# A change to a kernel

A Trainium2 kernel in Tile. Each change is traced through the code before it is run; then its result is given, and at the end why.

## The inputs

From the reference program:

~~~python
D_MODEL = 1024
BATCH = 1
SEQ = 1024
DEPTH = 1
SSM_HEADDIM = 64
SSM_HEADS = 16
SSM_INNER = SSM_HEADS * SSM_HEADDIM
SSM_GROUPS = 2
SSM_HPG = SSM_HEADS // SSM_GROUPS
SSM_STATE = 64
CONV_K = 4
CHUNK = 128
CONV_DIM = SSM_INNER + 2 * SSM_GROUPS * SSM_STATE
ATT_HEADS = 8
ATT_HEADDIM = 128
ATT_INNER = ATT_HEADS * ATT_HEADDIM
Q_BLOCK = 128
N_BRANCHES = 2
EPS = 1e-6
IN_SPLITS = (SSM_INNER, CONV_DIM, SSM_HEADS, ATT_INNER, ATT_INNER, ATT_INNER, ATT_INNER, ATT_HEADS, N_BRANCHES * D_MODEL)
IN_COLS = int(sum(IN_SPLITS))
CHUNK_2 = 64
D_MIX = D_MODEL
HEAD_DIM = 64
ATT_WIDTH = 3 * D_MIX // 8
ATT_HEADS_2 = ATT_WIDTH // HEAD_DIM
ATT_PAST_CHUNKS = 8
ATT_BAND = (ATT_PAST_CHUNKS + 1) * CHUNK_2
REL_CLIP = 128
ML_WIDTH = 3 * D_MIX // 8
ML_HEADS = ML_WIDTH // HEAD_DIM
CONV_WIDTH = 4
GLA_WIDTH = D_MIX - ATT_WIDTH - ML_WIDTH
GLA_HEADS = 4
GLA_DV = GLA_WIDTH // GLA_HEADS
GLA_DK = GLA_DV // 2
GLA_KW = GLA_HEADS * GLA_DK
GLA_RANK = 16
GLA_TAU = 16.0
def setup_inputs(seed=0):
    out = dict(first_inputs(seed))
    for name, value in second_inputs(seed + 1).items():
        if name != "x":
            out[name + "_2"] = value
    return out
def setup_inputs(seed=0):
    import zlib
    import numpy as np
    out = dict(_drawn_inputs(seed))
    spreads = {}
    factors = {'b_ada': 6.868,
     'norm_w': 3.819,
     'conv_b': 8.0,
     'd_skip': 129.427,
     'ssm_norm_w': 5.922,
     'b_gate': 21.34,
     'b_alpha_2': 4.986,
     'rel_bias_2': 8.0,
     'ml_norm_g_2': 3.247}
    for name, (base, spread) in spreads.items():
        noise = np.random.default_rng([zlib.crc32(name.encode()), seed]).standard_normal(out[name].shape)
        drawn = base * np.exp(spread * noise) if base else spread * noise
        out[name] = __import__('jax').numpy.asarray(drawn.astype(out[name].dtype))
    for name, factor in factors.items():
        out[name] = (out[name] * factor).astype(out[name].dtype)
    return out
~~~

## The kernel

This version passes the check below. Parts that the changes do not touch are left out, as marked.

~~~python
from contextlib import ExitStack
import concourse.bass as bass
import concourse.tile as tile
from concourse import mybir
from concourse.masks import make_identity
from concourse._compat import with_exitstack
F32 = mybir.dt.float32
F32R = mybir.dt.float32r
I32 = mybir.dt.int32
RSQ, RSA, RSF = 0x5F1FFFF9 - 2 ** 31, 2.38924456, 0.703952253
RSC = 3.0 / 8 * RSF ** 5
AF = mybir.ActivationFunctionType
ALU = mybir.AluOpType
# ... lines 14 to 21 stand in the diff
BP = 2
# ... lines 23 to 30 stand in the diff
T = 1024
D = 1024
KT = D // P
NT = T // P
EPS = 1e-6
NEG = -1e30
def chain(*gens):
    for g in gens:
        yield from g
def blend(ch, fill, rho):
    tc = tf = 0.0
    ch, fill = iter(ch), iter(fill)
    live = [True, True]
    while any(live):
        i = 1 if live[1] and (not live[0] or tf < tc * rho) else 0
        try:
            d = next((ch, fill)[i]) or 0.0
        except StopIteration:
            live[i] = False
            continue
        if i:
            tf += d
        else:
            tc += d
        yield d
def run_all(g):
    for _ in g:
        pass
# ... lines 59 to 65 left out
):
    nc = tc.nc
    V, A, G, PE, SP = nc.vector, nc.scalar, nc.gpsimd, nc.tensor, nc.sync
    cst = ctx.enter_context(tc.tile_pool(name="cst", bufs=1))
# ... lines 70 to 79 left out
        return dr.tile(list(shape), F32, name=name)
    def acc():
        return ps_a.tile([P, 512], F32, tag="acc", name="acc")
    def psb():
        return ps_b.tile([P, 512], F32, tag="psb", name="psb")
    idf = cst.tile([P, P], F32, name="idf")
# ... lines 86 to 92 left out
    G.affine_select(out=tri_u, in_=ones, pattern=[[1, P]], compare_op=ALU.is_ge, fill=0.0,
                    base=0, channel_multiplier=-1)
    G.affine_select(out=sel, in_=ones, pattern=[[0, P]], compare_op=ALU.is_ge, fill=0.0,
                    base=-(P - 1), channel_multiplier=1)
# ... lines 97 to 106 left out
    at = {}
    o = 0
    for nm, ap in names:
        at[nm] = (o, ap.shape[0])
        o += ap.shape[0]
    def load_cols(pool, dst, parts):
        n = sum(ap.shape[0] for ap in parts)
        rows = pool.tile([n, P], F32, tag="rows", name="rows", bufs=2)
# ... lines 115 to 119 left out
        pt = psb()
        PE.transpose(pt[:, :n], rows, idf[:n, :n])
        V.tensor_copy(out=dst, in_=pt[:, :n])
# ... lines 123 to 143 left out
        A.activation(out=aexp, in_=aexp, func=AF.Exp)
# ... lines 145 to 151 left out
        (lo_eng or V).tensor_tensor(out=lo, in0=src, in1=tsum(hi), op=ALU.subtract)
    def rsqrt(dst, src, scale):
        V.tensor_scalar(out=dst, in0=src, scalar1=scale, scalar2=EPS, op0=ALU.mult, op1=ALU.add)
        G.tensor_tensor(out=dst, in0=dst, in1=mhalf[:, :src.shape[-1]], op=ALU.pow)
    def w_view(W):
        return W.rearrange("(k p) n -> p k n", p=P)
    def wload(W, segs):
        n = sum(s[1] for s in segs)
        res = []
# ... lines 161 to 205 left out
    with tc.tile_pool(name="p0", bufs=1) as p0:
# ... lines 207 to 211 left out
        def x_tile(t):
            xt = stg[1][:, t, :]
            SP.dma_start(out=xt, in_=x[0, t * P:t * P + P, :])
            sq = p0.tile([P, D], F32, tag="sq", name="sq", bufs=1)
# ... lines 216 to 282 left out
        V.tensor_scalar(out=ch, in0=col("c"), scalar1=0.5, scalar2=None, op0=ALU.mult)
        A.activation(out=cs_, in_=ch, func=AF.Tanh)
        V.scalar_tensor_tensor(out=cs_, in0=cs_, scalar=1.0, in1=ch, op0=ALU.add, op1=ALU.mult)
# ... lines 286 to 329 left out
    with tc.tile_pool(name="sc1", bufs=1) as sc:
# ... lines 331 to 341 left out
        V.tensor_scalar(out=cwh, in0=cols1[:, at["conv_b"][0]:at["conv_b"][0] + 50], scalar1=0.5, scalar2=None,
                        op0=ALU.mult)
# ... lines 344 to 354 left out
        def conv_tile(w, ci, tile_i, dst):
# ... lines 356 to 360 left out
            A.activation(out=dst, in_=raw[:, 4:], func=AF.Identity, scale=cwh[:, 10 + 30 + tile_i:10 + 31 + tile_i],
                         bias=cwh[:, tile_i:tile_i + 1])
# ... lines 363 to 456 left out
            S = sc.tile([P, 256], F32, tag="S", name="S", bufs=2)
# ... lines 458 to 464 left out
            def turn(cc):
                pts[cc] = psb()
                for i in range(2):
                    PE.transpose(pts[cc][:, i * P:i * P + P], xs[2 * j + i][:, cc * P:cc * P + P], idf)
# ... lines 469 to 471 left out
                L = sc.tile([P, 4, P], F32, tag="L", name="L", bufs=3)
# ... lines 473 to 585 left out
        pt = psb()
# ... lines 587 to 590 left out
        pt = psb()
        PE.transpose(pt[0:NT, :P], r8, idf)
        r8T = sc.tile([NT, P], F32, name="r8T")
        V.tensor_copy(out=r8T, in_=pt[0:NT, :P])
# ... lines 595 to 603 left out
    V.tensor_scalar(out=bgh, in0=col("b_gate"), scalar1=0.5, scalar2=None, op0=ALU.mult)
# ... lines 605 to 618 left out
    with tc.tile_pool(name="sc2", bufs=1, reuse_waits="tile") as sc:
# ... lines 620 to 647 left out
            vh = sc.tile([P, NT, P], F32R, tag="vh", name="vh", bufs=2)
            vl = sc.tile([P, NT, P], F32R, tag="vl", name="vl", bufs=2)
# ... lines 650 to 655 left out
        def fox_chain(h):
# ... lines 657 to 666 left out
                W = sc.tile([P, T], F32, tag="W", name="W", bufs=3)
# ... lines 668 to 671 left out
                mx = sc.tile([P, 4], F32, tag="mx", name="mx", bufs=4)
# ... lines 673 to 691 left out
            def value(jq):
                op_ = psb()
                oo = op_[:, :256]
                nk = 2 * jq + 2
                pp = {}
                def turn(kp):
                    last = kp == nk // 2 - 1
                    pt = psb()
                    for u in range(2):
                        kb = 2 * kp + u
                        for i in range(2):
                            if last and u == 1 and i == 0:
                                continue
                            PE.transpose(pt[:, u * 256 + i * P:u * 256 + i * P + P],
                                         rows[2 * jq + i][:, kb * P:kb * P + P], idf)
                    ph = sc.tile([P, 512], F32R, tag="ph", name="ph", bufs=2)
                    pl = sc.tile([P, 512], F32R, tag="pl", name="pl", bufs=2)
                    if last:
                        for r in (slice(0, 256), slice(384, 512)):
                            split(pt[:, r], ph[:, r], pl[:, r])
                    else:
                        split(pt, ph, pl)
                    pp[kp] = ph, pl
                def product(kp):
                    last = kp == nk // 2 - 1
                    ph, pl = pp[kp]
                    for u in range(2):
                        kb = 2 * kp + u
                        lo_ = P if (last and u == 1) else 0
                        r = slice(u * 256 + lo_, u * 256 + 256)
                        od = oo[:, lo_:]
                        PE.matmul(od, lhsT=vh[:, kb, :], rhs=ph[:, r], start=kb == 0, stop=False)
                        PE.matmul(od, lhsT=vh[:, kb, :], rhs=pl[:, r], start=False, stop=False)
                        PE.matmul(od, lhsT=vl[:, kb, :], rhs=ph[:, r], start=False, stop=kb == nk - 1)
                for kp in range(nk // 2 + 1):
                    if kp < nk // 2:
                        turn(kp)
                        yield 0.43
                    if kp:
                        product(kp - 1)
                        yield 0.64
                at_ = sc.tile([P, 256], F32, tag="at", name="at", bufs=2)
                SP.dma_start(out=at_, in_=za_d[h * P:h * P + P, jq * 256:jq * 256 + 256])
                V.scalar_tensor_tensor(out=at_, in0=at_, scalar=0.5, in1=oo, op0=ALU.mult, op1=ALU.mult)
                SP.dma_start(out=att_d[h * P:h * P + P, jq * 256:jq * 256 + 256], in_=at_)
            rows = {}
# ... lines 738 to 760 left out
    with tc.tile_pool(name="bp", bufs=1, reuse_waits="tile") as bp:
# ... lines 762 to 796 left out
        with tc.tile_pool(name="sc4", bufs=1, reuse_waits="tile") as sc:
# ... lines 798 to 800 left out
            def bcast(r):
                pr = psb()
# ... lines 803 to 807 left out
            def out_half(half):
# ... lines 809 to 812 left out
                for j in range(4):
                    w = wload(w_out, [(256 * j, 256)])
                    for i in range(2):
# ... lines 816 to 831 left out
                        else:
                            for s_, e_, sc_ in ((s1, V, 1.0), (s2, G, fw)):
                                sq = sc.tile([P, 512], F32, tag="sq", name="sq", bufs=3)
# ... lines 835 to 843 left out
                w_ = sc.tile([P, 4], F32, tag="w_", name="w_", bufs=2)
# ... lines 845 to 850 left out
                pr = bcast(v[:, 4:8])
# ... lines 852 to 857 left out
                pr = bcast(v[:, 0:4])
# ... lines 859 to 894 left out
    s5 = ctx.enter_context(tc.tile_pool(name="s5", bufs=1, reuse_waits="tile"))
# ... lines 896 to 900 left out
    V.tensor_scalar(out=mlc, in0=cols2[:, 32:35], scalar1=0.25, scalar2=None, op0=ALU.mult)
    glc = s5.tile([P, 2], F32, name="glc")
    V.tensor_scalar(out=glc, in0=cols2[:, 35:37], scalar1=0.5, scalar2=None, op0=ALU.mult)
    def row_stage():
        return s5.tile([P, 512], F32, tag="t2", name="t2", bufs=3)
    def gate_ml(i):
        w = wload(W2, [(MO + P * i, P), (MG + P * i, P)])
        t1 = s5.tile([P, T], F32, tag="gt1", name="gt1")
        def ev1(half, ts, pa):
            A.activation(out=t1[:, ts], in_=pa, func=AF.Tanh, scale=0.5)
            V.tensor_scalar(out=t1[:, ts], in0=t1[:, ts], scalar1=1.0, scalar2=mlc[:, i:i + 1], op0=ALU.add,
                            op1=ALU.mult)
        yield from a_form(w, 0, hT, ev1)
        def ev2(half, ts, pa):
            t2 = row_stage()
            A.activation(out=t2, in_=pa, func=AF.Tanh, scale=0.5)
            V.scalar_tensor_tensor(out=t2, in0=t2, scalar=1.0, in1=pa, op0=ALU.add, op1=ALU.mult)
            G.tensor_tensor(out=t2, in0=t2, in1=t1[:, ts], op=ALU.mult)
            SP.dma_start(out=gy_d[384 + i * P:384 + i * P + P, ts], in_=t2)
        yield from a_form(w, 1, hT, ev2)
# ... lines 921 to 928 left out
    def gate_att(i, n):
        w = wload(W2, [(OG + P * i, n * P)])
        for u in range(n):
            yield from silu_gate(w, u, P * (i + u), 0.5)
# ... lines 933 to 939 left out
        A.activation(out=vt[:, :n], in_=ap, func=AF.Copy)
        SP.dma_start(out=dst[t * P:t * P + P, a:a + n], in_=vt[:, :n])
    def ev_g1(t, pa):
        V.tensor_tensor(out=gif[:, t, :], in0=pa[:, 238:250], in1=bg12, op=ALU.add)
        V.tensor_copy(out=gaR[:, t, :], in_=pa[:, 250:266])
# ... lines 945 to 947 left out
        A.activation(out=vt[:, :266], in_=pa[:, :266], func=AF.Copy)
# ... lines 949 to 972 left out
        A.activation(out=u, in_=src, func=AF.Abs)
        A.activation(out=u, in_=u, func=AF.Exp, scale=-1.0)
        V.tensor_scalar(out=q, in0=u, scalar1=2.0, scalar2=None, op0=ALU.add)
        V.reciprocal(out=q, in_=q)
        V.tensor_tensor(out=u, in0=u, in1=q, op=ALU.mult)
        V.tensor_tensor(out=s2, in0=u, in1=u, op=ALU.mult)
        V.tensor_scalar(out=q, in0=s2, scalar1=1.0 / 19, scalar2=None, op0=ALU.mult)
        for i in range(8, 0, -1):
            V.scalar_tensor_tensor(out=q, in0=q, scalar=1.0 / (2 * i + 1), in1=s2, op0=ALU.add, op1=ALU.mult)
        V.scalar_tensor_tensor(out=q, in0=q, scalar=1.0, in1=u, op0=ALU.add, op1=ALU.mult)
        V.tensor_scalar(out=dst, in0=q, scalar1=2.0, scalar2=None, op0=ALU.mult)
# ... lines 984 to 986 left out
        V.tensor_scalar(out=x2, in0=src, scalar1=scale, scalar2=EPS, op0=ALU.mult, op1=ALU.add)
        V.tensor_scalar(out=y.bitcast(I32), in0=x2.bitcast(I32), scalar1=-0.5, scalar2=float(RSQ), op0=ALU.mult,
                        op1=ALU.add)
        V.tensor_tensor(out=a, in0=y, in1=y, op=ALU.mult)
        V.tensor_tensor(out=a, in0=a, in1=x2, op=ALU.mult)
        V.scalar_tensor_tensor(out=y, in0=a, scalar=-RSA, in1=y, op0=ALU.add, op1=ALU.mult)
        V.tensor_tensor(out=a, in0=y, in1=y, op=ALU.mult)
        V.tensor_tensor(out=a, in0=a, in1=x2, op=ALU.mult)
        V.scalar_tensor_tensor(out=a, in0=a, scalar=-10.0 / (3 * RSF ** 2), in1=a, op0=ALU.add, op1=ALU.mult)
        V.scalar_tensor_tensor(out=dst, in0=a, scalar=5.0 / RSF ** 4, in1=y, op0=ALU.add, op1=ALU.mult)
    def head_norm(pool, h, n):
        sq = pool.tile([P, n, 64], F32, tag="hsq", name="hsq", bufs=1)
        ssn = pool.tile([P, n], F32, tag="hss", name="hss", bufs=2)
        A.activation(out=sq, in_=h, func=AF.Square)
        V.tensor_reduce(out=ssn, in_=sq, axis=mybir.AxisListType.X, op=ALU.add)
        rsqrt_v(ssn, ssn, 1.0 / 64)
        V.scalar_tensor_tensor(out=h, in0=h, scalar=RSC, in1=ssn.unsqueeze(2).to_broadcast([P, n, 64]), op0=ALU.mult,
                               op1=ALU.mult)
    c2h = s5.tile([P, 24], F32, name="c2h")
    V.tensor_scalar(out=c2h, in0=cols2[:, 8:32], scalar1=0.5, scalar2=None, op0=ALU.mult)
# ... lines 1007 to 1010 left out
    wj = s5.tile([P, NT, 6], F32, name="wj")
# ... lines 1012 to 1019 left out
        V.tensor_copy(out=fr, in_=gif[:, :, 6:12])
        log1pexp(flat(l1), flat(fr), flat(small("u_")), flat(small("q_")), flat(small("s_")))
        V.scalar_tensor_tensor(out=fr, in0=fr, scalar=0.0, in1=l1, op0=ALU.min, op1=ALU.subtract)
        pt = psb()
# ... lines 1024 to 1026 left out
        V.tensor_copy(out=flat(bR), in_=pt[:, 0:48])
        V.tensor_copy(out=flat(bl), in_=pt[:, 48:96])
        V.tensor_tensor(out=uR, in0=gif[:, :, 0:6], in1=bR, op=ALU.subtract)
        pt = psb()
        PE.transpose(pt[0:48, 0:P], flat(uR), idf)
        uT = s5.tile([48, P], F32, name="uT")
        V.tensor_copy(out=uT, in_=pt[0:48, 0:P])
        cu = s5.tile([48, P], F32, name="cu")
        V.tensor_tensor_scan(out=cu, data0=zrow[0:48, :], data1=uT, initial=-3.0e38, op0=ALU.add, op1=ALU.max)
        pt = psb()
        PE.transpose(pt[:, 0:48], cu, idf[:48, :48])
        cR = small("cR")
        V.tensor_copy(out=flat(cR), in_=pt[:, 0:48])
        pt = psb()
        PE.matmul(pt[:, 0:48], lhsT=sel, rhs=flat(cR), start=True, stop=True)
        ul = small("ul")
        V.tensor_copy(out=flat(ul), in_=pt[:, 0:48])
# ... lines 1044 to 1050 left out
        V.tensor_tensor(out=MR, in0=cR, in1=mp, op=ALU.max)
# ... lines 1052 to 1070 left out
    V.tensor_copy(out=rg[:, 0:512], in_=rel[:, 256:257].to_broadcast([6, 512]))
    G.memset(rg[:, 767:768], 0.0)
    pt = psb()
    for i in range(2):
        PE.transpose(pt[:, 8 * i:8 * i + 6], rel[:, 1 + P * (1 - i):1 + P * (1 - i) + P], idf[:6, :6])
# ... lines 1076 to 1083 left out
    def store_y(pool, pt, k0, n, cs, gated):
        yo = pool.tile([P, n, P], F32, tag="yo", name="yo", bufs=2)
        src = pt[:, :n * P].rearrange("p (i t) -> p i t", i=n)
        if gated:
            SP.dma_start(out=yo, in_=gy_d[k0 * P:(k0 + n) * P, :].rearrange("(i p) t -> p i t", p=P)[:, :, cs])
            V.tensor_tensor(out=yo, in0=yo, in1=src, op=ALU.mult)
# ... lines 1090 to 1103 stand in the diff
        bs = sc
        bq = sc.tile([P, T], F32, name="bq")
# ... lines 1106 to 1112 left out
        def gla_prep():
# ... lines 1114 to 1117 left out
            for half in range(2):
                pt = psb()
                for i in range(4):
                    PE.transpose(pt[0:16, i * P:i * P + P], gaR[:, half * 4 + i, :], idf)
                V.tensor_copy(out=gaT[:, half * 512:half * 512 + 512], in_=pt[0:16, :])
            for half in range(2):
                ts = slice(half * 512, half * 512 + 512)
                pt = psb()
                PE.matmul(pt, lhsT=wal, rhs=gaT[:, ts], start=True, stop=True)
                A.activation(out=la[:, ts], in_=pt, func=AF.Identity, bias=cols2[:, 37:38])
            r_ = [bs.tile([P, T + 4], F32, tag="raw", name="raw", bufs=2)[:, :T] for _ in range(2)]
            log1pexp(bq, la, bq, r_[0], r_[1])
# ... lines 1130 to 1137 left out
        NL = 7
# ... lines 1139 to 1148 left out
        AT = [sc.tile([P, 4, P], F32, name=f"AT{i}") for i in range(2)]
        for i in range(2):
            G.memset(AT[i], 0.0)
        S = sc.tile([P, 256], F32, name="S")
        G.memset(S, 0.0)
        def dense_conv(i):
            w = wload(W2, [(MQ + P * i, P), (MK + P * i, P)])
            for ci, ti in ((0, i), (1, 3 + i)):
                raw = bs.tile([P, T + 4], F32, tag="raw", name="raw", bufs=2)
                dst = bs.tile([P, T], F32, tag="cv", name="cv", bufs=1)
                G.memset(raw[:, 0:4], 0.0)
                def ev(half, ts, pa):
                    A.activation(out=raw[:, 4 + half * 512:4 + half * 512 + 512], in_=pa, func=AF.Copy)
                yield from a_form(w, ci, hT, ev)
                A.activation(out=dst, in_=raw[:, 4:], func=AF.Copy, scale=c2h[:, 18 + ti:19 + ti])
                for j in range(3):
                    V.scalar_tensor_tensor(out=dst, in0=raw[:, 1 + j:1 + j + T],
                                           scalar=c2h[:, 6 * j + ti:6 * j + ti + 1], in1=dst, op0=ALU.mult,
                                           op1=ALU.add)
# ... lines 1168 to 1176 stand in the diff
            SP.dma_start(out=vg, in_=gv_d[cs, :])
            q, k = qk[:, 0, :], qk[:, 1, :]
            E = sc.tile([P, NL, P], F32, tag="E", name="E", bufs=2)
            bc_ = bq[:, cs]
            for l in range(NL):
                s = 64 >> l
                nbk = 64 // s
                bb = bc_.rearrange("p (b s) -> p b s", s=2 * s)
                V.tensor_tensor(out=E[:, l, :].rearrange("p (b s) -> p b s", s=2 * s), in0=bb,
# ... lines 1186 to 1191 stand in the diff
            for l in range(NL):
                s = 64 >> l
                Ev = E[:, l, :].rearrange("p (b z s) -> p b z s", z=2, s=s)
                kv = k.rearrange("p (b z s) -> p b z s", z=2, s=s)
                qv = q.rearrange("p (b z s) -> p b z s", z=2, s=s)
# ... lines 1197 to 1224 stand in the diff
                    l = l0 + u
                    s = 64 >> l
                    nbk = 64 // s
                    PE.matmul(pt[:, u * 256:u * 256 + 256], lhsT=E[:, l, :], rhs=qe[:, :, l, :], start=True,
                              stop=True)
                    V.copy_predicated(
                        out=at_.rearrange("p h (b z s) -> p h b z s", z=2, s=s)[:, :, :, 1, :],
# ... lines 1232 to 1245 stand in the diff
                    V.scalar_tensor_tensor(out=S[r, c_], in0=S[r, c_], scalar=ebt[r, cc:cc + 1],
# ... lines 1247 to 1256 stand in the diff
            run_all(b_form(w1, 266, hT, ev_g1, ts_=tt))
            run_all(b_form(w2, 266, hT, ev_g2, ts_=tt))
        run_all(dense_gqk())
# ... lines 1260 to 1269 stand in the diff
    def dense_band(p):
        w = wload(W2, [(OQ + P * p, P), (OK_ + P * p, P)])
        QS = [bs.tile([P, T], F32R, tag="QS", name="QS", bufs=QK) for _ in range(2)]
        KH = [bs.tile([P, T], F32R, tag="KH", name="KH", bufs=QK) for _ in range(2)]
        KL = [bs.tile([P, T], F32R, tag="KL", name="KL", bufs=QK) for _ in range(2)]
        stk[p] = (QS, KH, KL)
        def evq(half, ts, pa):
            for e in range(2):
                me, ot = slice(64 * e, 64 * e + 64), slice(64 - 64 * e, 128 - 64 * e)
                A.activation(out=QS[e][me, ts], in_=pa[me, :], func=AF.Copy, scale=0.125)
                V.scalar_tensor_tensor(out=QS[e][ot, ts], in0=pa[me, :], scalar=0.125, in1=tsum(QS[e][me, ts]),
                                       op0=ALU.mult, op1=ALU.subtract)
        yield from a_form(w, 0, hT, evq)
        def evk(half, ts, pa):
            for e in range(2):
                me, ot = slice(64 * e, 64 * e + 64), slice(64 - 64 * e, 128 - 64 * e)
                A.activation(out=KH[e][me, ts], in_=pa[me, :], func=AF.Copy)
                A.activation(out=KH[e][ot, ts], in_=pa[me, :], func=AF.Copy)
                V.tensor_tensor(out=KL[e][me, ts], in0=pa[me, :], in1=tsum(KH[e][me, ts]), op=ALU.subtract)
                V.tensor_tensor(out=KL[e][ot, ts], in0=pa[me, :], in1=tsum(KH[e][me, ts]), op=ALU.subtract)
# ... lines 1290 to 1296 stand in the diff
        for a, b in ((0, 512), (512, 640)):
            pt = psb()
            PE.matmul(pt[:, :b - a], lhsT=flip, rhs=hk[:, a:b], start=True, stop=True)
# ... lines 1300 to 1303 left out
    pv = {}
    def band_prep(pool, p):
        for e in range(2):
            bias_table(pool, 2 * p + e)
        vh = pool.tile([P, NT, P], F32R, tag="vh", name="vh")
        vl = pool.tile([P, NT, P], F32R, tag="vl", name="vl")
        for q in range(2):
            vf = wp.tile([P, 4, WID], F32, tag="wst", name="wst", bufs=2)
            r = slice(4 * q, 4 * q + 4)
# ... lines 1313 to 1364 stand in the diff
                    PE.matmul(ie[:, i * 132:i * 132 + 132], lhsT=qk[:, i, :],
# ... lines 1366 to 1374 stand in the diff
                    PE.matmul(sn[:, i * 132:i * 132 + 132], lhsT=krs[:, i * P:i * P + P],
                              rhs=vw[:, 2 * i:2 * i + 2, :].rearrange("p h d -> p (h d)"), start=True, stop=True)
                for h in range(6):
                    r = slice(64 * (h % 2), 64 * (h % 2) + 64)
# ... lines 1379 to 1401 stand in the diff
            return list(reversed(range(NT))) if REV and p == 2 else list(range(NT))
# ... lines 1403 to 1418 stand in the diff
                    b0, b1 = 512 * b, min(n, 512 * b + 512)
                    w_ = b1 - b0
                    for e in range(2):
                        if b == 0 or e == 0:
                            sp_ = psb()
# ... lines 1424 to 1459 stand in the diff
                    r = slice(64 * e, 64 * e + 64)
                    V.tensor_tensor(out=sa[r, :], in0=sa[r, :], in1=oo[r, P * e:P * e + P], op=ALU.mult)
# ... lines 1462 to 1472 stand in the diff
            for i, g in enumerate(cols):
                for k in ks_:
                    hi, lo = wg[g][k // 4]
                    kk = k % 4
                    po = pa[:, 256 * i:256 * i + 256]
# ... lines 1478 to 1491 stand in the diff
                A.activation(out=sq, in_=xr, func=AF.Square, accum_out=fss[:, t:t + 1])
                yield
        fss = sc.tile([P, NT], F32, name="fss")
        fg = s5.tile([P, D], F32, tag="gt1", name="fg")
        def fin_b():
            SP.dma_start(out=fg, in_=final_g_2.rearrange("(a d) -> a d", a=1).to_broadcast([P, D]))
# ... lines 1498 to 1504 stand in the diff
                sq = row_stage()
                r = sc.tile([P, 1], F32, tag="r", name="r", bufs=2)
                A.activation(out=sq, in_=xr, func=AF.Square, accum_out=r)
# ... lines 1508 to 1511 left out
                V.scalar_tensor_tensor(out=xr, in0=xr, scalar=r, in1=fg[:, 512:], op0=ALU.mult, op1=ALU.mult)
# ... lines 1513 to 1528 stand in the diff
            if k in (3, 4, 5):
# ... lines 1530 to 1532 left out
            for half in HORD:
                ts = slice(512 * half, 512 * half + 512)
# ... lines 1535 to 1544 stand in the diff
        "b_gates_2", "conv_w_2", "w_alpha_2", "b_alpha_2", "rel_bias_2", "ml_norm_g_2", "gla_norm_g_2", "w_out_2",
        "final_g_2"]
_OUTS = [((1, 1024, 1024), "float32")]
def kernel(**inputs):
# ... lines 1549 to 1551 left out
    from concourse import mybir as _mybir
    from concourse.bass_utils import run_bass_kernel_spmd as _run
# ... lines 1554 to 1559 left out
    for i, (shape, dtype) in enumerate(_OUTS):
# ... lines 1561 to 1566 left out
~~~

## The check

Each version is built for the chip and then run in the instruction-level simulator with its race detector on. The run must end, and the outputs must be finite and agree with the reference within bounds. A version can fail by a data race, a semaphore race, a deadlock, NaN or inf, wrong values, a read of memory that it has not written, or a refusal by the build. The simulator fills memory that was never written with NaN and refuses most reads of bytes that still belong to an earlier tile. Tile gives a tile its slot at its first write; tiles of one tag take their slots in the order in which the code first writes them, while other ready work may be reordered; a deadlock over slots is found when the kernel is built. The race detector takes semaphore waits and drains, with what follows from them, as order. Queue order serves between TensorE's matmuls and transposes, except in the row-tile case below; on another engine it does not order a compute instruction's write after an earlier compute instruction's read, whatever the distance. It also counts as data races, when nothing orders them, two engines on one PSUM bank and 32-partition quadrant, reads included; two matmuls from different row tiles of one tiling mode into one bank and quadrant; and two Pool instructions in which different Q7 cores both read or both write the same 16 partitions, the cores being counted from each operand's start partition. A wait on an engine's compute instruction covers its earlier compute instructions. Most reads of SBUF or PSUM bytes last written under another tensor's name are refused, padding included.

## Change 1, to the kernel above

~~~diff
--- before.py
+++ after.py
@@ -14,8 +14,8 @@
 PSUM = bass.MemoryType.PSUM
 DRAM = bass.MemoryType.DRAM
 P = 128
-RHO1 = 4.0
-RHO2 = (3.0, 3.0, 3.0, 3.0)
+RHO1 = 3.5
+RHO2 = (2.8, 2.8, 2.8, 2.8)
 QB = 1
 QE = 2
 HOLD = 3
@@ -23,8 +23,11 @@
 ADA = 6
 NP_ = (2, 3, 6, 7)
 GLATE = 2
+RG = 1.8
+RM = 1.8
+RB = (1.5, 1.2, 2.0, 1.0)
 QK = 2
-WB = 3
+WB = 4
 YA = 2
 REV = True
 HORD = (1, 0) if REV else (0, 1)
@@ -1090,14 +1093,27 @@
         else:
             A.activation(out=yo, in_=src, func=AF.Copy)
         SP.dma_start(out=y_d[k0 * P:(k0 + n) * P, :].rearrange("(i p) t -> p i t", p=P)[:, :, cs], in_=yo)
+    def pipe(n, first, pre, main, out):
+        for _ in first:
+            pass
+        for cc in range(n):
+            nxt = pre(cc + 1) if cc + 1 < n else iter(())
+            for i, d in enumerate(main(cc)):
+                yield d
+                next(nxt, None)
+                if cc and i == 1:
+                    yield from out(cc - 1)
+            for _ in nxt:
+                pass
+        yield from out(n - 1)
     def SG():
         return dense_g3(),
     def SM():
-        return dense_band(0), gate_att(0, 2), gate_ml(0)
+        return dense_band(0), gate_att(0, 2), band_prep(sq, 0), gate_ml(0)
     def SB0():
-        return gate_ml(1), dense_band(1)
+        return band_prep(sc, 1), dense_band(1), gate_ml(1)
     def SB1():
-        return gate_att(2, 1), dense_band(2)
+        return band_prep(sq, 2), dense_band(2), gate_att(2, 1)
     def SB2():
         return gate_ml(2),
     with tc.tile_pool(name="s7", bufs=1, reuse_waits="tile") as sc:
@@ -1168,9 +1184,9 @@
                 A.activation(out=raw[:, 4:], in_=dst, func=AF.Tanh)
                 V.scalar_tensor_tensor(out=dst, in0=raw[:, 4:], scalar=1.0, in1=dst, op0=ALU.add, op1=ALU.mult)
                 SP.dma_start(out=mqk_d[ti * P:ti * P + P, :], in_=dst)
-        def gla_chunk(cc):
+        gl = {}
+        def gla_pre(cc):
             cs = slice(cc * P, cc * P + P)
-            at_ = AT[cc % 2]
             qk = sc.tile([P, 2, P], F32, tag="gqk", name="gqk", bufs=2)
             SP.dma_start(out=qk, in_=gqk_d.rearrange("(i p) t -> p i t", p=P)[:, :, cs])
             vg = sc.tile([P, 256], F32, tag="vg", name="vg", bufs=2)
@@ -1186,6 +1202,14 @@
                                 in1=bb[:, :, s - 1:s].to_broadcast([P, nbk, 2 * s]), op=ALU.subtract)
             A.activation(out=E, in_=E, func=AF.Abs)
             A.activation(out=E, in_=E, func=AF.Exp, scale=-1.0)
+            qkd = sc.tile([P, 3, P], F32, tag="qkd", name="qkd", bufs=QE)
+            qx, kd, pr = qkd[:, 0, :], qkd[:, 1, :], qkd[:, 2, :]
+            G.tensor_tensor(out=pr, in0=q, in1=k, op=ALU.mult)
+            if cc:
+                A.activation(out=qx, in_=bc_, func=AF.Exp)
+            if cc < NT - 1:
+                A.activation(out=kd, in_=bc_, func=AF.Exp, scale=-1.0, bias=bq[:, cc * P + P - 1:cc * P + P])
+            yield
             qe = sc.tile([P, 4 * NL * 64], F32, tag="qe", name="qe", bufs=QE).rearrange(
                 "p (h l t) -> p h l t", h=4, l=NL)
             qc = sc.tile([P, NL, 64], F32, tag="qc", name="qc", bufs=QE)
@@ -1197,28 +1221,29 @@
                 V.tensor_tensor(out=Ev[:, :, 0, :], in0=Ev[:, :, 0, :], in1=kv[:, :, 0, :], op=ALU.mult)
                 V.tensor_tensor(out=qc[:, l, :].rearrange("p (b s) -> p b s", s=s), in0=Ev[:, :, 1, :],
                                 in1=qv[:, :, 1, :], op=ALU.mult)
+                if l == 3:
+                    yield
             for h in range(4):
                 G.tensor_scalar(out=qe[:, h], in0=qc, scalar1=hs4[:, h:h + 1], scalar2=0.0, op0=ALU.mult,
                                 op1=ALU.add)
-            qkd = sc.tile([P, 3, P], F32, tag="qkd", name="qkd", bufs=QE)
-            qx, kd, pr = qkd[:, 0, :], qkd[:, 1, :], qkd[:, 2, :]
-            G.tensor_tensor(out=pr, in0=q, in1=k, op=ALU.mult)
-            op_ = psb()
-            oo = op_[:, :256]
             if cc:
-                A.activation(out=qx, in_=bc_, func=AF.Exp)
                 V.tensor_tensor(out=qx, in0=qx, in1=q, op=ALU.mult)
+            if cc < NT - 1:
+                V.tensor_tensor(out=kd, in0=kd, in1=k, op=ALU.mult)
+            gl[cc] = E, qe, qx, kd, pr, vg
+        def gla_main(cc):
+            at_ = AT[cc % 2]
+            E, qe, qx, kd, pr, vg = gl[cc]
             kt = psb()
             PE.matmul(kt[:, P:P + 4], lhsT=pr, rhs=hs4, start=True, stop=True)
             ho = sc.tile([P, 4, 64], F32, tag="ho", name="ho", bufs=2)
             V.tensor_tensor(out=ho, in0=vg.rearrange("p (h d) -> p h d", h=4),
                             in1=kt[:, P:P + 4].unsqueeze(2).to_broadcast([P, 4, 64]), op=ALU.mult)
             if cc < NT - 1:
-                A.activation(out=kd, in_=bc_, func=AF.Exp, scale=-1.0, bias=bq[:, cc * P + P - 1:cc * P + P])
-                V.tensor_tensor(out=kd, in0=kd, in1=k, op=ALU.mult)
                 PE.transpose(kt[:, :P], kd, idf)
                 kr = sc.tile([P, P], F32, tag="kr", name="kr", bufs=1)
                 A.activation(out=kr, in_=kt[:, :P], func=AF.Copy)
+            yield 0.3
             for l0 in range(0, NL, 2):
                 pt = psb()
                 for u in range(min(2, NL - l0)):
@@ -1232,14 +1257,19 @@
                         mask=lm[:, l, :].rearrange("p (b s) -> p b s", s=s).unsqueeze(1).to_broadcast(
                             [P, 4, nbk, s]).bitcast(mybir.dt.uint32),
                         data=pt[:, u * 256:u * 256 + 256].rearrange("p (h b s) -> p h b s", h=4, s=s))
+                yield 0.43 * min(2, NL - l0)
+            if cc < NT - 1:
+                sn = psb()
+                PE.matmul(sn[:, :256], lhsT=kr, rhs=vg, start=True, stop=True)
+                yield 0.43
+            op_ = psb()
+            oo = op_[:, :256]
             if cc:
                 PE.matmul(oo, lhsT=qx, rhs=S, start=True, stop=False)
             for h in range(4):
                 PE.matmul(oo[:, 64 * h:64 * h + 64], lhsT=at_[:, h, :], rhs=vg[:, 64 * h:64 * h + 64],
                           start=cc == 0, stop=cc == 0 or h == 3)
             if cc < NT - 1:
-                sn = psb()
-                PE.matmul(sn[:, :256], lhsT=kr, rhs=vg, start=True, stop=True)
                 for h in range(4):
                     r = slice(32 * h, 32 * h + 32)
                     c_ = slice(64 * h, 64 * h + 64)
@@ -1247,10 +1277,15 @@
                                            in1=sn[r, c_], op0=ALU.mult, op1=ALU.add)
             V.tensor_tensor(out=ho, in0=ho, in1=oo.rearrange("p (h d) -> p h d", h=4), op=ALU.add)
             head_norm(sc, ho, 4)
+            gl[cc] = ho
+            yield 1.3
+        def gla_out(cc):
+            ho = gl[cc]
             pt = psb()
             for i in range(2):
                 PE.transpose(pt[:, i * P:i * P + P], ho[:, 2 * i:2 * i + 2, :].rearrange("p h d -> p (h d)"), idf)
-            return pt
+            store_y(sc, pt, 6, 2, slice(cc * P, cc * P + P), True)
+            yield 0.21
         w1 = wload(W2, [(MV + 146, 238), (MI, 12), (GA, 16)])
         w2 = wload(W2, [(OV + 264, 120), (MV, 146)])
         for tt in (range(0, 4), range(4, 8)):
@@ -1260,10 +1295,11 @@
         gla_prep()
         ml_gates()
         run_all(dense_gv())
+        first = gla_pre(0)
+        next(first)
         run_all(gate_gla())
-        for cc in range(NT):
-            store_y(sc, gla_chunk(cc), 6, 2, slice(cc * P, cc * P + P), True)
-        run_all(chain(dense_conv(0), dense_conv(1), dense_conv(2), *SG()))
+        run_all(blend(pipe(NT, first, gla_pre, gla_main, gla_out),
+                      chain(dense_conv(0), dense_conv(1), dense_conv(2), *SG()), RG))
     sq = ctx.enter_context(tc.tile_pool(name="sq", bufs=1, reuse_waits="tile"))
     bs = sq
     stk = {}
@@ -1290,7 +1326,7 @@
         yield from a_form(w, 1, hT, evk)
     tb = {}
     def bias_table(pool, h):
-        hk = sc.tile([P, 640], F32, tag="W", name="hk", bufs=3)
+        hk = sc.tile([P, 640], F32, tag="W", name="hk", bufs=WB)
         row = rg_d[h:h + 1, 0:640]
         SP.dma_start(out=hk, in_=bass.AP(tensor=row.tensor, offset=row.offset, ap=[[1, P], [1, 640]]))
         t_ = pool.tile([P, 640], F32, tag="tb", name="tb", bufs=2)
@@ -1313,52 +1349,53 @@
             SP.dma_start(out=vf[:, :, :P], in_=av_d.rearrange("(t p) c -> p t c", p=P)[:, r, P * p:P * p + P])
             split(vf[:, :, :P], vh[:, r, :], vl[:, r, :])
         pv[p] = vh, vl
+        yield 0.0
     with tc.tile_pool(name="s6", bufs=1, reuse_waits="tile") as sc:
         msk = sc.tile([P, P], F32, name="msk")
         G.memset(msk, 0.0)
         G.affine_select(out=msk, in_=msk, pattern=[[1, P]], compare_op=ALU.is_ge, fill=NEG, base=0,
                         channel_multiplier=-1)
-        qb = [sc.tile([P, 3, 2, P], F32, name=f"qb{i}") for i in range(QB)]
         va = [sc.tile([P, 6, 66], F32, name=f"va{i}") for i in range(2)]
-        for i in range(QB):
-            G.memset(qb[i], 0.0)
         for i in range(2):
             G.memset(va[i][:, :, 64:66], 1.0)
         st = sc.tile([P, 3, 2, 66], F32, name="st")
         G.memset(st, 0.0)
-        def ml_chunk(cc):
+        ml = {}
+        def ml_pre(cc):
             cs = slice(cc * P, cc * P + P)
-            q2, v2 = qb[cc % QB], va[cc % 2]
+            v2 = va[cc % 2]
             qk = sc.tile([P, 6, P], F32, tag="qk", name="qk", bufs=2)
             SP.dma_start(out=qk, in_=mqk_d.rearrange("(i p) t -> p i t", p=P)[:, :, cs])
             SP.dma_start(out=v2[:, :, 0:64], in_=mv_d[cs, :].rearrange("t (h d) -> t h d", h=6))
             L = sc.tile([P, 6, P], F32, tag="L", name="L", bufs=2)
             SP.dma_start(out=L, in_=nm_d[6 * cc:6 * cc + 6, :].unsqueeze(0).to_broadcast([P, 6, P]))
+            yield
             for h in range(6):
                 V.scalar_tensor_tensor(out=L[:, h, :], in0=L[:, h, :], scalar=uR[:, cc, h:h + 1], in1=msk,
                                        op0=ALU.add, op1=ALU.min)
+                if h == 2:
+                    yield
             A.activation(out=L, in_=L, func=AF.Exp)
-            for e in range(2):
-                r = slice(64 * e, 64 * e + 64)
-                A.activation(out=q2[r, :, e, :], in_=qk[r, 0:3, :], func=AF.Copy)
+            vw = sc.tile([P, 6, 66], F32, tag="vw", name="vw", bufs=2)
+            G.tensor_tensor(out=vw, in0=v2, in1=wj[:, cc].unsqueeze(2).to_broadcast([P, 6, 66]), op=ALU.mult)
+            ml[cc] = qk, v2, L, vw
+        def ml_main(cc):
+            qk, v2, L, vw = ml[cc]
             kr = psb()
             for i in range(3):
                 PE.transpose(kr[:, i * P:i * P + P], qk[:, 3 + i, :], idf)
             krs = sc.tile([P, 384], F32, tag="krs", name="krs", bufs=1)
             A.activation(out=krs, in_=kr[:, :384], func=AF.Copy, scale=0.125)
+            yield 0.32
             for i in range(3):
                 sp_ = psb()
-                PE.matmul(sp_[:, :256], lhsT=qk[:, 3 + i, :], rhs=q2[:, i].rearrange("p h t -> p (h t)"),
-                          start=True, stop=True)
+                for e in range(2):
+                    r = slice(64 * e, 64 * e + 64)
+                    PE.matmul(sp_[:, e * P:e * P + P], lhsT=qk[r, 3 + i, :], rhs=qk[r, i, :], start=True, stop=True)
                 Lv = L[:, 2 * i:2 * i + 2, :].rearrange("p h t -> p (h t)")
                 V.scalar_tensor_tensor(out=Lv, in0=sp_[:, :256], scalar=0.125, in1=Lv, op0=ALU.mult, op1=ALU.mult)
-            vw = sc.tile([P, 6, 66], F32, tag="vw", name="vw", bufs=1)
-            V.tensor_tensor(out=vw, in0=v2, in1=wj[:, cc].unsqueeze(2).to_broadcast([P, 6, 66]), op=ALU.mult)
-            ia = psb()
-            for h in range(6):
-                PE.matmul(ia[:, h * 66:h * 66 + 66], lhsT=L[:, h, :], rhs=v2[:, h, :], start=True, stop=True)
+                yield 0.43
             nu = sc.tile([P, 6, 66], F32, tag="nu", name="nu", bufs=1)
-            iav = ia[:, :396].rearrange("p (h d) -> p h d", h=6)
             if cc:
                 ie = psb()
                 for i in range(3):
@@ -1366,9 +1403,7 @@
                               rhs=st[:, i].rearrange("p h d -> p (h d)"), start=True, stop=True)
                 V.tensor_tensor(out=nu, in0=ie[:, :396].rearrange("p (h d) -> p h d", h=6),
                                 in1=iw[:, cc].unsqueeze(2).to_broadcast([P, 6, 66]), op=ALU.mult)
-                V.tensor_tensor(out=nu, in0=nu, in1=iav, op=ALU.add)
-            else:
-                A.activation(out=nu, in_=iav, func=AF.Copy)
+                yield 0.66
             if cc < NT - 1:
                 sn = psb()
                 for i in range(3):
@@ -1379,23 +1414,32 @@
                     sv = st[r, h // 2, h % 2, :]
                     V.scalar_tensor_tensor(out=sv, in0=sv, scalar=so[r, cc, h:h + 1],
                                            in1=sn[r, h * 66:h * 66 + 66], op0=ALU.mult, op1=ALU.add)
+                yield 0.66
+            ia = psb()
+            for h in range(6):
+                PE.matmul(ia[:, h * 66:h * 66 + 66], lhsT=L[:, h, :], rhs=v2[:, h, :], start=True, stop=True)
+            iav = ia[:, :396].rearrange("p (h d) -> p h d", h=6)
+            if cc:
+                V.tensor_tensor(out=nu, in0=nu, in1=iav, op=ALU.add)
+            else:
+                A.activation(out=nu, in_=iav, func=AF.Copy)
             dn = sc.tile([P, 6], F32, tag="dn", name="dn", bufs=2)
             A.activation(out=dn, in_=nu[:, :, 64:65].rearrange("p h d -> p (h d)"), func=AF.Abs)
             V.tensor_tensor(out=dn, in0=dn, in1=em[:, cc], op=ALU.max)
             V.reciprocal(out=dn, in_=dn)
-            hm = sc.tile([P, 6, 64], F32, tag="hm", name="hm", bufs=1)
+            hm = sc.tile([P, 6, 64], F32, tag="hm", name="hm", bufs=2)
             V.tensor_tensor(out=hm, in0=nu[:, :, 0:64], in1=dn.unsqueeze(2).to_broadcast([P, 6, 64]), op=ALU.mult)
             head_norm(sc, hm, 6)
+            ml[cc] = hm
+            yield 1.3
+        def ml_out(cc):
+            hm = ml[cc]
             pt = psb()
             for i in range(3):
                 PE.transpose(pt[:, i * P:i * P + P], hm[:, 2 * i:2 * i + 2, :].rearrange("p h d -> p (h d)"), idf)
-            return pt
-        for cc in range(NT):
-            store_y(sc, ml_chunk(cc), 3, 3, slice(cc * P, cc * P + P), False)
-        for i, g in enumerate(SM()):
-            if i == BP:
-                band_prep(sq, 0)
-            run_all(g)
+            store_y(sc, pt, 3, 3, slice(cc * P, cc * P + P), False)
+            yield 0.32
+        run_all(blend(pipe(NT, ml_pre(0), ml_pre, ml_main, ml_out), chain(*SM()), RM))
     with tc.tile_pool(name="s8", bufs=1, reuse_waits="tile") as sc:
         ys = {}
         def order(p):
@@ -1403,16 +1447,15 @@
         def put(qt):
             cs = slice(qt * P, qt * P + P)
             split(ys[qt], hT[0][:, 2, cs], hT[1][:, 2, cs])
-        def band_chain(p):
+        def band(p):
             QS, KH, KL = stk[p]
-            if p not in pv:
-                band_prep(sc, p)
             vh, vl = pv[p]
-            for qt in order(p):
+            rows, op = {}, order(p)
+            def soft(qt):
                 n = P * min(5, qt + 1)
                 k0 = (qt + 1) * P - n
                 qsl = slice(qt * P, qt * P + P)
-                rows = [sc.tile([P, 640], F32, tag="W", name="W", bufs=WB) for _ in range(2)]
+                rows[qt] = [sc.tile([P, 640], F32, tag="W", name="W", bufs=WB) for _ in range(2)]
                 mx = [sc.tile([P, 4], F32, tag="mx", name="mx", bufs=4) for _ in range(2)]
                 nb = (n + 511) // 512
                 for b in range(nb):
@@ -1424,36 +1467,53 @@
                         so_ = sp_[:, 256 * b * e:256 * b * e + w_]
                         PE.matmul(so_, lhsT=QS[e][:, qsl], rhs=KH[e][:, k0 + b0:k0 + b1], start=True, stop=False)
                         PE.matmul(so_, lhsT=QS[e][:, qsl], rhs=KL[e][:, k0 + b0:k0 + b1], start=False, stop=True)
-                        V.tensor_tensor_reduce(out=rows[e][:, b0:b1], in0=so_,
+                        V.tensor_tensor_reduce(out=rows[qt][e][:, b0:b1], in0=so_,
                                                in1=tb[2 * p + e][:, 640 - n + b0:640 - n + b1], scale=-1.0,
                                                scalar=mx[e][:, 0:1] if b else -NEG * 10, op0=ALU.add, op1=ALU.min,
                                                accum_out=mx[e][:, b:b + 1])
+                        if b == 0:
+                            yield w_ / 1200
                 for e in range(2):
-                    W, m = rows[e], mx[e]
+                    W, m = rows[qt][e], mx[e]
                     A.activation(out=W[:, :n], in_=W[:, :n], func=AF.Exp, scale=-1.0, bias=m[:, nb - 1:nb],
                                  accum_out=m[:, 2:3])
                     V.reciprocal(out=m[:, 3:4], in_=m[:, 2:3])
                     V.tensor_scalar(out=W[:, :n], in0=W[:, :n], scalar1=m[:, 3:4], scalar2=None, op0=ALU.mult)
+                yield 0.2
+            def value(qt):
+                nk = min(5, qt + 1)
+                kg0 = qt + 1 - nk
+                qsl = slice(qt * P, qt * P + P)
                 op_ = psb()
                 oo = op_[:, :256]
-                nk = n // P
-                for kp in range(0, nk, 2):
+                pp = {}
+                steps = list(range(0, nk, 2))
+                def turn(kp):
                     m = min(2, nk - kp)
                     pt = psb()
                     for u in range(m):
                         for e in range(2):
                             PE.transpose(pt[:, u * 256 + e * P:u * 256 + e * P + P],
-                                         rows[e][:, (kp + u) * P:(kp + u) * P + P], idf)
+                                         rows[qt][e][:, (kp + u) * P:(kp + u) * P + P], idf)
                     ph = sc.tile([P, 512], F32R, tag="ph", name="ph", bufs=2)
                     pl = sc.tile([P, 512], F32R, tag="pl", name="pl", bufs=2)
                     split(pt[:, :256 * m], ph[:, :256 * m], pl[:, :256 * m])
-                    for u in range(m):
+                    pp[kp] = ph, pl
+                def product(kp):
+                    ph, pl = pp[kp]
+                    for u in range(min(2, nk - kp)):
                         kb = kp + u
-                        kg = k0 // P + kb
                         r = slice(u * 256, u * 256 + 256)
-                        PE.matmul(oo, lhsT=vh[:, kg, :], rhs=ph[:, r], start=kb == 0, stop=False)
-                        PE.matmul(oo, lhsT=vh[:, kg, :], rhs=pl[:, r], start=False, stop=False)
-                        PE.matmul(oo, lhsT=vl[:, kg, :], rhs=ph[:, r], start=False, stop=kb == nk - 1)
+                        PE.matmul(oo, lhsT=vh[:, kg0 + kb, :], rhs=ph[:, r], start=kb == 0, stop=False)
+                        PE.matmul(oo, lhsT=vh[:, kg0 + kb, :], rhs=pl[:, r], start=False, stop=False)
+                        PE.matmul(oo, lhsT=vl[:, kg0 + kb, :], rhs=ph[:, r], start=False, stop=kb == nk - 1)
+                for i in range(len(steps) + 1):
+                    if i < len(steps):
+                        turn(steps[i])
+                        yield 0.43
+                    if i:
+                        product(steps[i - 1])
+                        yield 0.64
                 sa = sc.tile([P, P], F32, tag="sa", name="sa", bufs=HOLD + 1)
                 SP.dma_start(out=sa, in_=gy_d[P * p:P * p + P, qsl])
                 for e in range(2):
@@ -1462,11 +1522,20 @@
                 if p < 2:
                     SP.dma_start(out=y_d[P * p:P * p + P, qsl], in_=sa)
                 ys[qt] = sa
-                yield
+            def part(a, b, end=None):
+                if a == 0:
+                    yield from soft(op[0])
+                for i in range(a, b):
+                    if i + 1 < NT:
+                        yield from soft(op[i + 1])
+                    yield from value(op[i])
+                    if end:
+                        end(op[i])
+            return part
         x4_d = dram("x4_d", [T, 512])
         WO = w_out_2[0]
         wg = {}
-        def proj(t, cols):
+        def proj(t, cols, res):
             ts = slice(t * P, t * P + P)
             pa = acc()
             ks_ = [0, 1, 6, 7, 3, 4, 5, 2]
@@ -1478,14 +1547,17 @@
                     PE.matmul(po, lhsT=hT[0][:, k, ts], rhs=hi[:, kk, :256], start=k == 0, stop=False)
                     PE.matmul(po, lhsT=hT[0][:, k, ts], rhs=lo[:, kk, :256], start=False, stop=False)
                     PE.matmul(po, lhsT=hT[1][:, k, ts], rhs=hi[:, kk, :256], start=False, stop=k == 2)
+                    yield 0.32
             xr = sc.tile([P, 512], F32, tag="xr", name="xr", bufs=2)
             SP.dma_start(out=xr, in_=x3_d[ts, 256 * cols[0]:256 * cols[0] + 512])
-            return pa, xr
+            res[:] = pa, xr
         def fin_a():
             for g in (0, 1):
                 wg[g] = wload(WO, [(256 * g, 256)])
             for t in order(2):
-                pa, xr = proj(t, (0, 1))
+                res = []
+                yield from proj(t, (0, 1), res)
+                pa, xr = res
                 V.tensor_tensor(out=xr, in0=xr, in1=pa, op=ALU.add)
                 SP.dma_start(out=x4_d[t * P:t * P + P, :], in_=xr)
                 sq = row_stage()
@@ -1498,7 +1570,9 @@
             for g in (2, 3):
                 wg[g] = wload(WO, [(256 * g, 256)])
             for t in range(NT):
-                pa, xr = proj(t, (2, 3))
+                res = []
+                yield from proj(t, (2, 3), res)
+                pa, xr = res
                 x4 = sc.tile([P, 512], F32, tag="W", name="x4", bufs=WB)
                 SP.dma_start(out=x4, in_=x4_d[t * P:t * P + P, :])
                 V.tensor_tensor(out=xr, in0=xr, in1=pa, op=ALU.add)
@@ -1513,16 +1587,10 @@
                 SP.dma_start(out=out[0, t * P:t * P + P, 0:512], in_=x4)
                 SP.dma_start(out=out[0, t * P:t * P + P, 512:1024], in_=xr)
                 yield
-        run_all(band_chain(0))
-        band_prep(sc, 1)
-        run_all(chain(*SB0()))
-        run_all(band_chain(1))
-        band_prep(sq, 2)
-        run_all(chain(*SB1()))
-        last = band_chain(2)
-        for _ in range(HOLD):
-            next(last)
-        run_all(chain(*SB2()))
+        run_all(blend(band(0)(0, NT), chain(*SB0()), RB[0]))
+        run_all(blend(band(1)(0, NT), chain(*SB1()), RB[1]))
+        last = band(2)
+        run_all(blend(last(0, HOLD), chain(*SB2()), RB[2]))
         for k in (0, 1, 3, 4, 5, 6, 7):
             ya = sc.tile([P, T], F32, tag="ya", name="ya", bufs=YA)
             SP.dma_start(out=ya, in_=y_d[k * P:k * P + P, :])
@@ -1535,10 +1603,7 @@
                 split(ya[:, ts], hT[0][:, k, ts], hT[1][:, k, ts], lo_eng=G if k % 2 else V)
         for qt in order(2)[:HOLD]:
             put(qt)
-        for qt in order(2)[HOLD:]:
-            next(last)
-            put(qt)
-        run_all(fin_a())
+        run_all(blend(last(HOLD, NT, put), fin_a(), RB[3]))
         run_all(fin_b())
 _INS = ["x", "c", "w_ada", "b_ada", "norm_w", "w_in", "conv_w", "conv_b", "dt_bias", "a_log", "d_skip",
         "ssm_norm_w", "b_f", "b_gate", "w_proj_ssm", "w_proj_att", "w_out", "final_norm_w", "norm_g_2", "w_in_2",
~~~

### Trace

1. The hunks, in order.
   - Constants: new blend rates RHO1/RHO2, RG, RM, RB; `WB` goes 3 to 4.
   - `pipe` is added; `SM`, `SB0`, `SB1` now contain `band_prep`.
   - GLA chunk is split into `gla_pre`, `gla_main`, `gla_out`; `qkd` moves earlier, `sn` moves before `oo`.
   - GLA driver: `first` is started before `gate_gla`, then `blend(pipe(...), chain(dense_conv..., SG))`.
   - `hk` takes `bufs=WB`; `band_prep` becomes a generator.
   - mLSTM chunk is split; `qb` is removed, scores use `qk[r, ...]` on 64 partitions; `vw` moves to Pool with 2 slots, `hm` gets 2 slots.
   - Band: `soft`, `value`, `part`; `rows[qt]` replaces `rows`.
   - `proj` and `fin_a` yield; the last bands are blended with `fin_a`.

2. `pipe`, by hand. For cc=0, `first` is drained, then `pre(1)` is stepped between the yields of `main(0)` and drained. For cc=3, `out(2)` comes after the second yield of `main(3)`. For cc=7, `nxt` is `iter(())`, then `out(7)` ends the loop. `gl[cc]` is set by `pre(cc)` before `main(cc)` reads it, and is replaced by `ho` before `out(cc)` reads it. Consistent.

3. GLA slots. Does any tag need three live tiles? E, qe, `qkd`, `vg` of cc and cc+1 are live together: two, and QE is 2. `ho` of cc is first written while `ho` of cc-1 awaits `gla_out`: two, bufs=2. `kr` has one slot and its only reader is in the same `gla_main`. `sn` and `op_` are open together in PSUM, as their order was merely swapped; no `gla_out` falls between them because that comes at i==1. No cycle appears here.

4. GLA data. At cc=0 `qx` is not written, and `if cc:` guards the matmul that reads it. At cc=7 `kd` is neither written nor read. S is read by `rhs=S` before the four updates in code order. `gy_d` rows for GLA come from `gate_gla`, run before any `gla_out`; `gv_d` from `dense_gv`, run before `first`. Values hold.

5. mLSTM inputs. `va[(cc+1) % 2]` is written by `ml_pre(cc+1)` while `ml_main(cc)` uses the other buffer; the readers of the same buffer, in `ml_pre(cc-1)` and `ml_main(cc-1)`, are already in the code, so a dependency orders them. `vw` on Pool reads SBUF operands only and writes SBUF: legal. L, `qk`, `vw` have two slots for two live tiles; `hm` has two slots too. `mqk_d` was written in the earlier stage.

6. mLSTM scores. The old form multiplied K=128 rows of `qk[:, 3+i, :]` by the zero-padded `q2[:, i]`, one matmul into `sp_[:, :256]`. The new form is `for e in range(2): r = slice(64 * e, 64 * e + 64)` with `PE.matmul(sp_[:, e * P:e * P + P], lhsT=qk[r, 3 + i, :], rhs=qk[r, i, :], start=True, stop=True)`. Arithmetic: head 2i+e is the 64 rows at 64e, so the product equals the padded one. Columns: e=0 takes 0 to 127, e=1 takes 128 to 255, disjoint. The second `start=True` clears written-bits of the bank, but nothing accumulates afterwards, so the data stays.
   Where do they run in the array? e=0 has operands starting at partition 0 with K=64, row tile 0; e=1 starts at partition 64 with K=64, row tile 64. Both have 128 output partitions, hence one tiling mode. Both write `sp_`, a `[P, 512]` F32 tile, 2048 bytes, exactly one bank, on all four quadrants.

7. Is anything between those two matmuls? At cc=0, i=0, the PE stream has e=0 then e=1, with no yield and no reader of `sp_` between them; the Vector read of `sp_[:, :256]` follows both. A scheduler could place other PE work between, but that adds no wait on e=0's completion. The dependency tracking gives two TensorE writes queue order only, and the Trainium skill's PSUM page says that different row tiles may not access one PSUM bank at the same time, measured as a collision on hardware. The check counts exactly this pair as a race, whichever columns are named. It recurs for i=0..2 in all eight chunks: 24 pairs.

8. Does splitting by K leave anything that rescues it, such as both matmuls falling on one row tile? The start partition of the operands fixes the row: 0 and 64 per the TensorE page of the Trainium skill. They differ, so the exception to queue order applies.

9. Band with its fill. `dense_band(1)` now writes QS, KH, KL (QK=2, both slots held by pair 0) while `band(0)` still reads them. Deadlock? The new first write waits for the readers of pair 0; those readers need psb, W, ph, pl, `mx`, `sa`, none produced by `dense_band(1)`, and `dense_band` holds only acc and weight tiles. `band_prep(sc, 1)` comes earlier in the fill and takes W slots of its own; `tb` and `vh` in `sc` are separate from those of pair 0 in `sq`. Pair 2 reuses `sq` after band 0 ended. The fill's blocked evictions hold up nothing the chain needs, so no cycle is visible. `a_form` is left out.

10. `fin_a` blended with the last bands. Could `proj` read `hT[0][:, 2, ts]` before `put`? Order is 7..0 with three already put. `proj` costs 16 × 0.32 = 5.12 per tile, so its first k=2 read of the fourth tile is at tf = 15.36 + 2.24 = 17.6. `put(4)` lands at tc near 1.05 + 3.21 = 4.26, `put(3)` near 7.2. With rate 1.0 the fill never leads by more than a step, so every put precedes its read.

11. Space. In s6, `qb` gives back 3072 bytes, `vw` adds 1600 (1584 padded to 32) and `hm` 1536: +64; `WB` adds 2560 there and in s8. The total cannot be formed from the printed lines.

12. Weighing. Pipelines, slots and values hold as printed; the space sum stays open but small. The two half-height score matmuls from row tiles 0 and 64 into one bank are unordered on every schedule, starting in the first mLSTM chunk. The forecast is a data race, reported as a PSUM bank conflict between TensorE writes.

Verdict before the run: it fails with a data race (chance of passing: 5 in 100).

### Result

The version failed with a data race.

~~~text
PsumBankConflict: PSUM bank conflict (core 0): PE WRITE(psb_13934) and the earlier PE WRITE(psb_13934) both use PSUM bank 7, partitions 0-31, and nothing orders them: the earlier instruction is PE instruction #7650 and engine PE is only synchronized with PE instructions through #7595. PSUM collision: two Tensor Engine matmuls from different row tiles (stationary operands at SBUF partitions 0 and 64, tiling mode 64x128) write the same PSUM bank quadrant (partitions 0-127 and 0-127) without ordering. The PE array runs different row tiles of one tiling mode concurrently; on trn2 this is NRT error 1004 (PSUM_COLLISION) at 4 or more fp32 columns per matmul and silently wrong sums at 1-2 columns.
Prior Instruction I-13935 :  PE Matmult out=[dt.float32@psb_13934_set:[[512, 128], [1, 128]]] in=[dt.float32@qk_13885_set:[[768, 64], [1, 128]], dt.float32@qk_13885_set+384:[[768, 64], [1, 128]]] start_tensor_calc=True stop_tensor_calc=True tile_size=(64, 128) tile_position=(0, 0) 
Current Instruction I-13936 :  PE Matmult out=[dt.float32@psb_13934_set+128:[[512, 128], [1, 128]]] in=[dt.float32@qk_13885_set+49152:[[768, 64], [1, 128]], dt.float32@qk_13885_set+49536:[[768, 64], [1, 128]]] start_tensor_calc=True stop_tensor_calc=True tile_size=(64, 128) tile_position=(64, 0)  update:S[PE_49]+=5
~~~

## Trying a fix

Steps 6 to 8 found this: I-13935 and I-13936 are the e=0 and e=1 score matmuls, tile positions (0, 0) and (64, 0), both into psb_13934, bank 7. The repair tried here keeps the halves out of one bank, so each takes its own `psb()` tile.

~~~diff
--- before.py
+++ after.py
@@ -1389,10 +1389,10 @@
             yield 0.32
             for i in range(3):
-                sp_ = psb()
                 for e in range(2):
                     r = slice(64 * e, 64 * e + 64)
-                    PE.matmul(sp_[:, e * P:e * P + P], lhsT=qk[r, 3 + i, :], rhs=qk[r, i, :], start=True, stop=True)
-                Lv = L[:, 2 * i:2 * i + 2, :].rearrange("p h t -> p (h t)")
-                V.scalar_tensor_tensor(out=Lv, in0=sp_[:, :256], scalar=0.125, in1=Lv, op0=ALU.mult, op1=ALU.mult)
+                    sp_ = psb()
+                    PE.matmul(sp_[:, :P], lhsT=qk[r, 3 + i, :], rhs=qk[r, i, :], start=True, stop=True)
+                    Lv = L[:, 2 * i + e, :]
+                    V.scalar_tensor_tensor(out=Lv, in0=sp_[:, :P], scalar=0.125, in1=Lv, op0=ALU.mult, op1=ALU.mult)
                 yield 0.43
             nu = sc.tile([P, 6, 66], F32, tag="nu", name="nu", bufs=1)
~~~

Two live tiles never share a bank, and a reused slot waits for its Vector reader, which waited for the earlier matmul, so the row tiles become ordered. Head 2i+e keeps its columns and arithmetic. Each chunk now takes six score tiles instead of three, each freed by one read that needs no later tile, so no slot cycle arises. SBUF use is unchanged. The remaining risk is a hidden fault in the band stages, which the failed run had not reached. Chance of passing: 80 in 100.

The patched version passed the check.

The run confirms the bank separation; the patched version was not run on a chip. The patch cures the fault and keeps the change. It gives up the shared score tile: each `i` now needs two Vector reads. "so the row tiles become ordered" is too wide: the two matmuls of one `i` stay unordered in separate banks, and only reuse of a slot adds a wait. The printed lines show no second place to mend.

## Why change 1 failed

The deciding rule is in the check's text and in the Trainium skill's PSUM page: queue order does not serve between different row tiles of one tiling mode that write one bank and quadrant, and disjoint columns do not help. Before the change, a single full-height matmul over the zero-padded `q2` wrote both heads from one row tile.

A chip would be harmed: for 4 or more columns per matmul the message gives error 1004, and here there are 128.

The trace in hindsight. Steps 6 and 7 decided it, and their count of 24 pairs holds: 3 × 8.

One step is false. Step 9 says `band_prep(sc, 1)` "takes W slots of its own"; `hk` has `tag="W"` in the same `sc`, so it shares the four `WB` slots with the rows of `soft`.

Step 9 also rested on the left-out `a_form`, and step 4 on the left-out `gate_gla`. The patched version keeps the pipelines, the SBUF slots and `WB = 4`, so the doubts about deadlock, values and the space left open in step 11 are settled for the check.

To carry over. When matmuls write one PSUM bank and quadrant, as after a zero-padded full-height matmul is split into partition-sliced halves, compare their operands' start partitions; different row tiles of one tiling mode need separate banks or quadrants, or a wait or an explicit drain between them, even at disjoint columns.
